# A change to a kernel

A Trainium2 kernel in Tile for eight cores. Each change is traced through the code before it is run; then its result is given, and at the end why.

## The inputs

From the reference program:

~~~python
D_MODEL = 1024
BATCH = 1
SEQ = 512
DEPTH = 2
N_A_LAYERS = DEPTH // 2
N_B_LAYERS = DEPTH - N_A_LAYERS
S5_GROUP = 16
S5_GROUPS = D_MODEL // S5_GROUP
S5_STATE = 64
DT_MIN = 1e-3
DT_MAX = 1e-1
LAMBDA_RE_MAX = -1e-4
HEAD_DIM = 64
N_Q_HEADS = D_MODEL // HEAD_DIM
N_KV_HEADS = 4
Q_PER_KV = N_Q_HEADS // N_KV_HEADS
WINDOW = 128
BLOCK = 128
D_FF = 4 * D_MODEL
NORM_EPS = 1e-5
kernel_name = "yoco_s5_swa_sink_hybrid"
_drawn_inputs = setup_float32
def setup_float32(seed: int = 0) -> dict:
    key = jax.random.key(0)
    ks = jax.random.split(key, 26)
    f32 = jnp.float32
    nrm = lambda k, shape, s: jax.random.normal(k, shape, f32) * s
    G, P, GC, D = S5_GROUPS, S5_STATE, S5_GROUP, D_MODEL
    HQ = N_Q_HEADS * HEAD_DIM
    HKV = N_KV_HEADS * HEAD_DIM
    x = jax.random.normal(ks[0], (BATCH, SEQ, D), f32)
    norm_mix = 1.0 + nrm(ks[1], (DEPTH, D), 0.02)
    norm_mlp = 1.0 + nrm(ks[2], (DEPTH, D), 0.02)
    norm_kv = 1.0 + nrm(ks[3], (D,), 0.02)
    norm_final = 1.0 + nrm(ks[4], (D,), 0.02)
    s5_a_re = -0.5 + nrm(ks[5], (N_A_LAYERS, G, P), 0.01)
    s5_a_im = (jnp.pi * jnp.arange(P, dtype=f32))[None, None, :] + nrm(ks[6], (N_A_LAYERS, G, P), 0.01)
    s5_log_dt = jax.random.uniform(ks[7], (N_A_LAYERS, G), f32, math.log(DT_MIN), math.log(DT_MAX))
    s5_b_re = nrm(ks[8], (N_A_LAYERS, G, P, GC), (2.0 * GC) ** -0.5)
    s5_b_im = nrm(ks[9], (N_A_LAYERS, G, P, GC), (2.0 * GC) ** -0.5)
    s5_c_re = nrm(ks[10], (N_A_LAYERS, G, GC, P), P ** -0.5)
    s5_c_im = nrm(ks[11], (N_A_LAYERS, G, GC, P), P ** -0.5)
    s5_d = nrm(ks[12], (N_A_LAYERS, D), 1.0)
    s5_w_glu = nrm(ks[13], (N_A_LAYERS, D, 2 * D), D ** -0.5)
    s5_b_glu = nrm(ks[14], (N_A_LAYERS, 2 * D), 0.01)
    w_kv = nrm(ks[15], (D, 2 * HKV), D ** -0.5)
    b_kv = nrm(ks[16], (2 * HKV,), 0.01)
    w_q = nrm(ks[17], (N_B_LAYERS, D, HQ), D ** -0.5)
    b_q = nrm(ks[18], (N_B_LAYERS, HQ), 0.01)
    sinks = nrm(ks[19], (N_B_LAYERS, N_Q_HEADS), 0.5)
    w_o = nrm(ks[20], (N_B_LAYERS, HQ, D), HQ ** -0.5)
    b_o = nrm(ks[21], (N_B_LAYERS, D), 0.01)
    w_mlp_in = nrm(ks[22], (DEPTH, D, D_FF), D ** -0.5)
    w_mlp_out = nrm(ks[23], (DEPTH, D_FF, D), D_FF ** -0.5)
    return {"x": x, "norm_mix": norm_mix, "norm_mlp": norm_mlp, "norm_kv": norm_kv,
            "norm_final": norm_final, "s5_a_re": s5_a_re, "s5_a_im": s5_a_im,
            "s5_log_dt": s5_log_dt, "s5_b_re": s5_b_re, "s5_b_im": s5_b_im,
            "s5_c_re": s5_c_re, "s5_c_im": s5_c_im, "s5_d": s5_d, "s5_w_glu": s5_w_glu,
            "s5_b_glu": s5_b_glu, "w_kv": w_kv, "b_kv": b_kv, "w_q": w_q, "b_q": b_q,
            "sinks": sinks, "w_o": w_o, "b_o": b_o, "w_mlp_in": w_mlp_in,
            "w_mlp_out": w_mlp_out}
def setup_float32(seed=0):
    import zlib
    import numpy as np
    out = dict(_drawn_inputs(seed))
    spreads = {}
    factors = {'norm_mix': 6.371,
     'norm_kv': 8.0,
     'norm_final': 8.074,
     's5_a_re': 64.0,
     's5_b_glu': 8.0,
     'b_kv': 46.775,
     'b_q': 8.0,
     'sinks': 64.0,
     'b_o': 46.278}
    for name, (base, spread) in spreads.items():
        noise = np.random.default_rng([zlib.crc32(name.encode()), seed]).standard_normal(out[name].shape)
        drawn = base * np.exp(spread * noise) if base else spread * noise
        out[name] = __import__('jax').numpy.asarray(drawn.astype(out[name].dtype))
    for name, factor in factors.items():
        out[name] = (out[name] * factor).astype(out[name].dtype)
    return out
def setup_inputs():
    return {k: jnp.asarray(v).astype(jnp.bfloat16) for k, v in setup_float32(0).items()}
~~~

## The kernel

This version passes the check below.

~~~python
import numpy as np
import ml_dtypes
import concourse.bass as bass
from concourse import mybir
from concourse.kernels.custom_comms.operand import get_peer_info
from concourse.libnrt import PhysicalAddress, logical_to_physical_core_id
BF = mybir.dt.bfloat16
F32 = mybir.dt.float32
H16 = mybir.dt.float16
ALU = mybir.AluOpType
ACTF = mybir.ActivationFunctionType
AX = mybir.AxisListType
ALL = ("core_a", "core_b", "hbm")
G8 = [list(range(8))]
ENG3 = {mybir.EngineType.PE, mybir.EngineType.DVE, mybir.EngineType.Activation}
MAGIC = 12582912.0
EPS = 1e-5
TWO_PI = 6.2831853
def input_shard_spec():
    return {
        "s5_a_re": (None, ALL, None),
        "s5_a_im": (None, ALL, None),
        "s5_log_dt": (None, ALL),
        "s5_b_re": (None, ALL, None, None),
        "s5_b_im": (None, ALL, None, None),
        "s5_c_re": (None, ALL, None, None),
        "s5_c_im": (None, ALL, None, None),
        "s5_d": (None, ALL),
        "w_mlp_in": (None, None, ALL),
        "w_mlp_out": (None, ALL, None),
    }
def _consts():
    bf = ml_dtypes.bfloat16
    ident = np.eye(128, dtype=np.float32).astype(bf)
    fc = np.zeros((128, 78), np.float32)
    fc[:, 0:9] = np.arange(9)
    fc[:64, 9], fc[64:, 9] = .25, .5
    fc[:64, 10], fc[64:, 10] = .5, .75
    fc[:, 11] = .25
    fc[:64, 12], fc[64:, 12] = 1., -1.
    fc[:, 13] = TWO_PI * fc[:, 12]
    fc[:, 14:78] = np.arange(64)
    i = np.arange(64)[:, None]
    j = np.arange(192)[None, :]
    diff = i + 128 - j
    band = (diff >= 0) & (diff < 128)
    masks = np.zeros((8, 128, 192), np.float32)
    for r in range(8):
        ok = band & (64 * r - 128 + j >= 0)
        m = np.where(ok, 0.0, 1e30)
        masks[r] = np.concatenate([m, m], axis=0)
    return ident, fc, masks.reshape(1024, 192).astype(bf)
def kernel(tc, ins, outs):
    nc = tc.nc
    v_, s_, g_, t_, sy = nc.vector, nc.scalar, nc.gpsimd, nc.tensor, nc.sync
    out = outs[0]
    ident_np, fc_np, mask_np = _consts()
    ident_d = nc.inline_tensor(ident_np, name="c_ident")
    fc_d = nc.inline_tensor(fc_np, name="c_fc")
    mask_d = nc.inline_tensor(mask_np, name="c_mask")
    def bc(ap, axis, n):
        ap = ap.unsqueeze(axis)
        shp = list(ap.shape)
        shp[axis] = n
        return ap.to_broadcast(shp)
    def copyx(eng, o, i):
        if eng is s_:
            s_.copy(o, i)
        else:
            eng.tensor_copy(o, i)
    import contextlib
    with contextlib.ExitStack() as es:
        P = es.enter_context(tc.sbuf_pool(name="main", bufs=1))
        PS = es.enter_context(tc.psum_pool(name="ps", bufs=7))
        PZ = es.enter_context(tc.psum_pool(name="pz", bufs=1))
        def psum(shape, dt=F32, name="ps"):
            return PS.tile(shape, dt, tag="ps", name=name)
        def sb(shape, dt, name, tag=None):
            return P.tile(shape, dt, name=name, tag=tag or name)
        pid_s = sy.partition_id()
        pid_t = t_.partition_id()
        pid_v = v_.partition_id()
        x = ins["x"]
        X1 = sb([128, 4, 1024], BF, "X1", "big")
        ar = sb([16, 128], BF, "ar")
        dr = sb([8, 128], BF, "dr")
        ldt = sb([128, 8], BF, "ldt")
        ident = sb([128, 128], BF, "ident")
        fc = sb([128, 78], F32, "fc")
        Y = sb([128, 2, 8, 16], BF, "Y")
        Cn = sb([128, 2, 2, 64], BF, "Cn")
        sy.dma_start(out=ident[:], in_=ident_d[:, :])
        for i, nm in enumerate(["s5_a_re", "s5_a_im"]):
            sy.dma_start(out=ar[8 * i:8 * i + 8, :].rearrange("g (a p) -> g a p", a=2), in_=bc(ins[nm][0], 1, 2))
        sy.dma_start(out=ldt[:], in_=ins["s5_log_dt"][0].partition_broadcast(128))
        sy.dma_start(out=fc[:], in_=fc_d[:, :])
        xv = x[0].rearrange("(k t u) d -> t k u d", t=2, u=4)
        for i, nm in enumerate(["s5_c_re", "s5_c_im"]):
            sy.dma_start(out=Cn[:, i, :, :], in_=bc(ins[nm][0].rearrange("g c p -> (g c) p"), 1, 2))
        for q in range(2):
            for t2 in range(2):
                sy.dma_start(out=X1[64 * t2:64 * t2 + 64, 2 * q:2 * q + 2, :], in_=xv[t2][:, 2 * q:2 * q + 2, :])
        for i, nm in enumerate(["s5_b_re", "s5_b_im"]):
            for d in range(2):
                g_.dma_start(out=Y[64 * d:64 * d + 64, i, :, :], in_=ins[nm][0].rearrange("g p c -> p g c"))
        sy.dma_start(out=dr[:].rearrange("g (t c) -> g t c", t=8), in_=bc(ins["s5_d"][0].rearrange("(g c) -> g c", c=16), 1, 8))
        gm = sb([128, 128], BF, "gm")
        sy.dma_start(out=gm[:], in_=ins["norm_mix"][0, bass.ds(pid_s * 128, 128)].partition_broadcast(128))
        wglu = sb([128, 8, 2048], BF, "wglu", "W")
        xr = sb([64, 1024], BF, "xr")
        NV = 48
        vec = sb([NV, 128], BF, "vec")
        brow = sb([1, 3600], BF, "brow")
        mask = sb([128, 192], BF, "mask")
        rows = lambda ap: ap.rearrange("(m p) -> m p", p=128)
        small = [
            (xr[:], x[0, bass.ds(pid_s * 64, 64), :]),
            (brow[:, 0:2048], ins["s5_b_glu"][:, :]),
            (vec[8:24, :], ins["norm_mlp"][:, :].rearrange("l (m p) -> (l m) p", p=128)),
            (vec[0:8, :], rows(ins["norm_mix"][1])),
            (vec[24:32, :], rows(ins["norm_kv"][:])),
            (vec[32:40, :], rows(ins["b_o"][0])),
            (vec[40:48, :], rows(ins["norm_final"][:])),
        ]
        late_small = [
            (brow[:, 2048:2560], ins["b_kv"][:].unsqueeze(0)),
            (brow[:, 2560:3584], ins["b_q"][:, :]),
            (brow[:, 3584:3600], ins["sinks"][:, :]),
            (mask[:], mask_d[bass.ds(pid_s * 128, 128), :]),
        ]
        for kc in range(8):
            sy.dma_start(out=wglu[:, kc, :], in_=ins["s5_w_glu"][0, kc * 128:kc * 128 + 128, :])
            if kc < 7:
                sy.dma_start(out=small[kc][0], in_=small[kc][1])
        win, wout = [], []
        win0 = sb([128, 8, 512], BF, "win0")
        def load_in(l, wi, trig=None, qs=(0, 1)):
            for q in qs:
                d = sy.dma_start(out=wi[:, 4 * q:4 * q + 4, :],
                                 in_=ins["w_mlp_in"][l, 512 * q:512 * q + 512, :].rearrange("(a p) f -> p a f", p=128))
                if trig is not None:
                    after(d, trig)
            if qs[0] == 0:
                win.append(wi)
        def load_out(l, wo, trig, qs=(0, 1)):
            for q in qs:
                d = sy.dma_start(out=wo[:, 2 * q:2 * q + 2, :],
                                 in_=ins["w_mlp_out"][l, 256 * q:256 * q + 256, :].rearrange("(a p) f -> p a f", p=128))
                after(d, trig)
            if qs[0] == 0:
                wout.append(wo)
        load_in(0, win0, None, (0,))
        wkv = sb([128, 8, 512], BF, "wkv")
        def load_kv(k0, k1, trig=None):
            d = sy.dma_start(out=wkv[:, k0:k1, :], in_=ins["w_kv"][128 * k0:128 * k1, :].rearrange("(a p) f -> p a f", p=128))
            if trig is not None:
                after(d, trig)
        wq = sb([128, 8, 1024], BF, "wq")
        W2 = sb([128, 16384], BF, "W2", "W")
        wo_ = W2[:, 0:8192].rearrange("p (a f) -> p a f", a=8)
        def after(dma, trig):
            tc.add_manual_dep(dma.ins, trig.ins.name,
                              mybir.DependencyInfo(mybir.DependencyClass.Sync, mybir.DependencyReason.DATA), reason="pace")
        wqr = W2[:, 8192:16384].rearrange("p (a f) -> p a f", a=8)
        def load_q(q, trig):
            after(sy.dma_start(out=wqr[:, 2 * q:2 * q + 2, :],
                               in_=ins["w_q"][0, 256 * q:256 * q + 256, :].rearrange("(a p) f -> p a f", p=128)), trig)
        def load_o(q, trig):
            if True:
                after(sy.dma_start(out=wo_[:, 4 * q:4 * q + 4, :],
                                   in_=ins["w_o"][0, 512 * q:512 * q + 512, :].rearrange("(a p) f -> p a f", p=128)), trig)
        tt = lambda o, a, b, op: v_.tensor_tensor(out=o, in0=a, in1=b, op=op)
        gt = lambda o, a, b, op: g_.tensor_tensor(out=o, in0=a, in1=b, op=op)
        tw = sb([128, 4], F32, "tw")
        preload = lambda i, src, fn: s_.activation(tw[:, i:i + 1], src, fn, scale=0.0)
        ones = sb([128, 128], BF, "ones")
        hones = sb([128, 128], H16, "hones")
        id2 = sb([128, 64], H16, "id2")
        pz = PZ.tile([128, 512], F32, name="pz")
        def warm(n):
            for _ in range(n):
                t_.matmul(pz[:].rearrange("p (a b) -> p a b", a=4), lhsT=ident[:], rhs=bc(ones[:], 1, 4), start=True, stop=True)
        nh = sb([128, 4], F32, "nh")
        qp = sb([128, 1], F32, "qp")
        Az = sb([128, 8, 144], H16, "Az")
        Az2 = sb([128, 8, 128], H16, "Az2")
        Bp = sb([128, 8, 240], H16, "Bp")
        zc = sb([128, 8, 65], H16, "zc")
        zs = sb([128, 8, 65], H16, "zs")
        id16 = sb([128, 128], H16, "id16")
        swp = sb([128, 128], H16, "swp")
        kva = sb([128, 4, 10, 64], H16, "kva")
        s5 = tc.manual_schedule(engines=ENG3 | {mybir.EngineType.Pool})
        s5.__enter__()
        v_.memset(ones[:], 1.0)
        v_.memset(hones[:], 0.0)
        for h in range(2):
            v_.memset(hones[64 * h:64 * h + 64, 64 * h:64 * h + 64], 1.0)
        v_.memset(nh[:], -0.5)
        v_.memset(qp[:], TWO_PI / 4)
        v_.memset(Bp[:, :, 0:112], 0.0)
        v_.memset(Bp[:, :, 128:240], 0.0)
        v_.memset(zc[:, :, 0:1], 0.0)
        r8m = sb([128, 8, 64], F32, "r8m")
        v_.memset(r8m[:, :, 0:1], 0.0)
        v_.memset(zs[:, :, 0:1], 0.0)
        v_.tensor_copy(tw[:, 3:4], ones[:, bass.ds(pid_v, 1)])
        preload(0, ones[:, 0:1], ACTF.Exp)
        hT = sb([128, 8, 64], F32, "hT")
        jv, off, oc = fc[:, 0:9], fc[:, 9:11], fc[:, 11:12]
        sg, sg2, kk = fc[:, 12:13], fc[:, 13:14], fc[:, 14:78]
        dt = sb([128, 8], F32, "dt")
        s_.activation(dt[:], ldt[:], ACTF.Exp)
        pa = psum([128, 16], BF, "pa")
        t_.transpose(pa[:], ar[:], ident[0:16, 0:16])
        t_.matmul(pz[:, 0:16], lhsT=ident[:], rhs=ones[:, bass.ds(pid_t, 16)], start=True, stop=True)
        v_.tensor_copy(id16[:], ident[:])
        for h in range(2):
            v_.tensor_copy(id2[64 * h:64 * h + 64, :], id16[64 * h:64 * h + 64, 64 * h:64 * h + 64])
        v_.tensor_copy(swp[:, 0:64], id16[:, 64:128])
        v_.tensor_copy(swp[:, 64:128], id16[:, 0:64])
        lre = sb([128, 8], F32, "lre")
        aim = sb([128, 8], F32, "aim")
        dsk = sb([128, 8], F32, "dsk")
        red = sb([128, 8], F32, "red")
        f = sb([128, 8], F32, "f")
        f8 = sb([128, 2, 8], F32, "f8")
        mg = sb([128, 160], F32, "mg")
        an = sb([128, 160], F32, "an")
        rn = sb([128, 160], F32, "rn")
        lgj = lambda t: t[:, 0:144].rearrange("p (l g j) -> p l g j", l=2, g=8)
        jb = bc(bc(jv, 1, 2), 2, 8)
        v_.tensor_scalar(out=lre[:], in0=pa[:, 0:8], scalar1=-1e-4, scalar2=None, op0=ALU.min)
        v_.tensor_copy(aim[:], pa[:, 8:16])
        tt(red[:], lre[:], dt[:], ALU.mult)
        v_.scalar_tensor_tensor(out=f[:], in0=aim[:], scalar=0.15915494309189535, in1=dt[:], op0=ALU.mult, op1=ALU.mult)
        v_.tensor_scalar(out=f8[:, 0], in0=f[:], scalar1=8.0, scalar2=None, op0=ALU.mult)
        v_.tensor_scalar(out=f8[:, 1], in0=f8[:, 0], scalar1=MAGIC, scalar2=MAGIC, op0=ALU.add, op1=ALU.subtract)
        tt(f8[:, 0], f8[:, 0], f8[:, 1], ALU.subtract)
        a2 = sb([128, 8, 64], F32, "a2")
        rc = sb([128, 512], F32, "rc")
        rs_ = sb([128, 512], F32, "rs_")
        a2f = a2[:].rearrange("p g k -> p (g k)")
        gt(a2[:], bc(kk, 1, 8), bc(f8[:, 0], 2, 64), ALU.mult)
        tt(lgj(mg), jb, bc(bc(red[:], 1, 2), 3, 9), ALU.mult)
        v_.tensor_copy(mg[:, 144:160].rearrange("p (a g) -> p a g", a=2), bc(red[:], 1, 2))
        s_.activation(mg[:], mg[:], ACTF.Exp)
        preload(1, mg[:, 0:1], ACTF.Sin)
        g_.tensor_copy(r8m[:, :, 1:64], bc(lgj(mg)[:, 0, :, 8], 2, 63))
        ss = sb([128, 4], F32, "ss")
        junk = sb([128, 1024], BF, "junk", "part0")
        def square(u):
            s_.activation(junk[:], X1[:, u, :], ACTF.Square, accum_out=ss[:, u:u + 1])
        tt(lgj(an), jb, bc(bc(f[:], 1, 2), 3, 9), ALU.mult)
        tt(lgj(an), lgj(an), bc(bc(off, 2, 8), 3, 9), ALU.add)
        v_.tensor_scalar(out=an[:, 144:152], in0=f[:], scalar1=0.25, scalar2=None, op0=ALU.add)
        v_.tensor_copy(an[:, 152:160], f[:])
        v_.tensor_scalar(out=rn[:], in0=an[:], scalar1=MAGIC, scalar2=MAGIC, op0=ALU.add, op1=ALU.subtract)
        tt(an[:], an[:], rn[:], ALU.subtract)
        s_.activation(an[:], an[:], ACTF.Sin, scale=TWO_PI)
        ka = sb([128, 6, 8], F32, "ka")
        tt(ka[:, 0], lre[:], lre[:], ALU.mult)
        tt(ka[:, 1], aim[:], aim[:], ALU.mult)
        tt(ka[:, 0], ka[:, 0], ka[:, 1], ALU.add)
        v_.reciprocal(ka[:, 0], ka[:, 0])
        v_.tensor_scalar(out=rs_[:], in0=a2f, scalar1=MAGIC, scalar2=MAGIC, op0=ALU.add, op1=ALU.subtract)
        tt(rs_[:], a2f, rs_[:], ALU.subtract)
        pc = psum([128, 2, 128], BF, "pc")
        for i in range(2):
            t_.transpose(pc[:, i, :], Cn[:, i].rearrange("p a b -> p (a b)"), ident[:])
        pdk = psum([128, 8], BF, "pdk")
        t_.transpose(pdk[:], dr[:], ident[0:8, 0:8])
        CT = sb([128, 2, 8, 16], BF, "CT")
        for u in range(4):
            square(u)
            if u == 0:
                s_.copy(CT[:].rearrange("p a g c -> p a (g c)"), pc[:])
        s_.copy(dsk[:], pdk[:])
        s_.activation(rc[:], rs_[:], ACTF.Abs)
        s_.activation(rs_[:], rs_[:], ACTF.Sin, scale=sg2)
        s_.activation(rc[:], rc[:], ACTF.Sin, scale=-TWO_PI, bias=qp[:])
        L = sb([128, 160], F32, "L")
        tt(L[:], an[:], mg[:], ALU.mult)
        Lv = lgj(L)
        c1, s1 = L[:, 144:152], L[:, 152:160]
        Am = sb([128, 8, 9, 16], H16, "Am")
        At = sb([128, 8, 9, 16], H16, "At")
        stt = v_.scalar_tensor_tensor
        stt(out=ka[:, 1], in0=c1, scalar=-1.0, in1=lre[:], op0=ALU.add, op1=ALU.mult)
        tt(ka[:, 2], s1, aim[:], ALU.mult)
        stt(out=ka[:, 4], in0=c1, scalar=-1.0, in1=aim[:], op0=ALU.add, op1=ALU.mult)
        tt(ka[:, 3], s1, lre[:], ALU.mult)
        tt(ka[:, 1], ka[:, 1], ka[:, 2], ALU.add)
        tt(ka[:, 3], ka[:, 3], ka[:, 4], ALU.subtract)
        stt(out=ka[:, 4], in0=ka[:, 1], scalar=sg, in1=ka[:, 0], op0=ALU.mult, op1=ALU.mult)
        stt(out=ka[:, 5], in0=ka[:, 3], scalar=sg, in1=ka[:, 0], op0=ALU.mult, op1=ALU.mult)
        E = sb([128, 2, 8, 8], F32, "E")
        Et = sb([128, 2, 8, 8], F32, "Et")
        kb = lambda i: bc(bc(ka[:, i], 1, 2), 3, 8)
        Lr = Lv[:, :, :, 7::-1]
        tt(E[:], Lr, kb(4), ALU.mult)
        tt(Et[:], Lr, kb(5), ALU.mult)
        tt(E[:, 0], E[:, 0], Et[:, 1], ALU.add)
        tt(E[:, 1], E[:, 1], Et[:, 0], ALU.subtract)
        VT = sb([128, 8, 8, 16], H16, "VT")
        Vt = sb([128, 8, 8, 16], H16, "Vt", "part3")
        tt(Vt[:], bc(Y[:, 1], 2, 8), bc(E[:, 1], 3, 16), ALU.mult)
        tt(VT[:], bc(Y[:, 0], 2, 8), bc(E[:, 0], 3, 16), ALU.mult)
        tt(VT[:], VT[:], Vt[:], ALU.add)
        rsx = sb([128, 4], F32, "rsx")
        gt(At[:], bc(CT[:, 1], 2, 9), bc(Lv[:, 1], 3, 16), ALU.mult)
        g_.tensor_scalar(out=ss[:], in0=ss[:], scalar1=1.0 / 1024, scalar2=EPS, op0=ALU.mult, op1=ALU.add)
        gt(rsx[:], ss[:], nh[:], ALU.pow)
        gt(Am[:], bc(CT[:, 0], 2, 9), bc(Lv[:, 0], 3, 16), ALU.mult)
        for i in range(10):
            t_.matmul(pz[:].rearrange("p (a b) -> p a b", a=4), lhsT=CT[:, 0].rearrange("p g c -> p (g c)"), rhs=bc(ones[:], 1, 4), start=True, stop=True)
        pv_ = psum([128, 8, 128], H16, "pv")
        for g in range(8):
            t_.transpose(pv_[:, g, :], VT[:, g].rearrange("p t c -> p (t c)"), id16[:])
        V = sb([128, 8, 128], H16, "V")
        for h in range(2):
            s_.copy(V[:, 4 * h:4 * h + 4], pv_[:, 4 * h:4 * h + 4])
        rh = sb([128, 2, 512], H16, "rh")
        s_.copy(rh[:, 0], rc[:])
        s_.copy(rh[:, 1], rs_[:])
        preload(2, rc[:, 0:1], ACTF.Gelu_apprx_tanh)
        warm(4)
        un = sb([128, 8, 4, 16], H16, "un")
        for u in range(4):
            stt(out=un[:, :, u, :], in0=X1[:, u, bass.ds(pid_v * 128, 128)].rearrange("p (g c) -> p g c", c=16),
                scalar=rsx[:, u:u + 1], in1=gm[:].rearrange("p (g c) -> p g c", c=16), op0=ALU.mult, op1=ALU.mult)
        pu = psum([128, 8, 64], H16, "pu")
        for g in range(8):
            for t2 in range(2):
                h = slice(64 * t2, 64 * t2 + 64)
                t_.transpose(pu[h, g, :], un[h, g].rearrange("p u c -> p (u c)"), id16[h, h])
        U = sb([128, 8, 64], H16, "U")
        azv = Az[:].rearrange("p g (j c) -> p g j c", c=16)
        gt(azv[:, 0:4], Am[:, 0:4], At[:, 0:4], ALU.add)
        v_.tensor_copy(U[:], pu[:])
        tt(azv[:, 4:8], Am[:, 4:8], At[:, 4:8], ALU.add)
        Ud = sb([128, 8, 64], H16, "Ud")
        gt(Ud[:], U[:], bc(dsk[:], 2, 64), ALU.mult)
        p1 = psum([128, 8, 64], F32, "p1")
        p2 = psum([128, 8, 64], F32, "p2")
        for g in range(8):
            t_.matmul(p1[:, g, :], lhsT=V[:, g, :], rhs=U[:, g, :], start=True, stop=True)
        for g in range(8):
            t_.matmul(p2[0:64, g, :], lhsT=V[:, g, 64:128], rhs=U[:, g, :], start=True, stop=True)
            t_.matmul(p2[64:128, g, :], lhsT=V[:, g, 0:64], rhs=U[:, g, :], start=True, stop=True)
        v_.tensor_copy(Bp[:, :, 112:128], VT[:, :, 7, :])
        w1 = sb([128, 512], H16, "w1")
        w2 = sb([128, 512], H16, "w2")
        tt(w1[:], p1[:].rearrange("p g k -> p (g k)"), rc[:], ALU.mult)
        tt(w2[:], p2[:].rearrange("p g k -> p (g k)"), rs_[:], ALU.mult)
        tt(w1[:], w1[:], w2[:], ALU.add)
        z = sb([128, 512], H16, "z")
        v_.tensor_tensor_scan(out=z[:], data0=r8m[:].rearrange("p g k -> p (g k)"), data1=w1[:], initial=0.0,
                              op0=ALU.mult, op1=ALU.add)
        tt(zc[:, :, 1:65], z[:].rearrange("p (g k) -> p g k", g=8), rh[:, 0].rearrange("p (g k) -> p g k", g=8), ALU.mult)
        tt(zs[:, :, 1:65], z[:].rearrange("p (g k) -> p g k", g=8), rh[:, 1].rearrange("p (g k) -> p g k", g=8), ALU.mult)
        MT = sb([128, 8, 128], H16, "MT")
        for q in (1, 0):
            ps2 = psum([128, 4, 128], F32, "ps2")
            t_.matmul(ps2[:], lhsT=swp[:], rhs=Az[:, 4 * q:4 * q + 4, 16:144], start=True, stop=True)
            s_.copy(Az2[:, 4 * q:4 * q + 4, :], ps2[:])
            pm = psum([128, 4, 128], F32, "pm")
            for g4 in range(4):
                g = 4 * q + g4
                for tp in range(8):
                    t_.matmul(pm[:, g4, 16 * tp:128], lhsT=Bp[:, g, 112 - 16 * tp:240 - 16 * tp],
                              rhs=Az[:, g, 0:128 - 16 * tp], start=(tp == 0), stop=(tp == 7), skip_group_check=True)
            s_.copy(MT[:, 4 * q:4 * q + 4, :], pm[:])
        py = psum([128, 4, 128], F32, "py")
        terms = [(lambda g: Ud[:, g, :], lambda g: id16[:]), (lambda g: zc[:, g, 0:64], lambda g: Az[:, g, 16:144]),
                 (lambda g: zs[:, g, 0:64], lambda g: Az2[:, g]), (lambda g: U[:, g, :], lambda g: MT[:, g, :])]
        for i, (lt, rt_) in enumerate(terms):
            for g4 in range(4):
                for gh in range(2):
                    g = gh * 4 + g4
                    t_.matmul(py[64 * gh:64 * gh + 64, g4, :], lhsT=lt(g), rhs=rt_(g), start=(i == 0 and g4 == 0), stop=(i == 3),
                              skip_group_check=True)
        yg = sb([128, 8, 4, 16], H16, "yg")
        s_.activation(yg[:].rearrange("p t g c -> p g t c"), py[:].rearrange("p g (t c) -> p g t c", c=16), ACTF.Gelu_apprx_tanh)
        ysb = sb([128, 8, 64], H16, "ysb")
        yv = ysb[:].rearrange("p s (k t) -> p t (s k)", t=8)
        for b in range(2):
            pt = psum([128, 4, 64], H16, f"pt{b}")
            for t in range(4 * b, 4 * b + 4):
                for gh in range(2):
                    h = slice(64 * gh, 64 * gh + 64)
                    t_.transpose(pt[h, t - 4 * b, :], yg[h, t].rearrange("p g c -> p (g c)"), id16[h, h])
            copyx(s_ if b == 0 else v_, yv[:, 4 * b:4 * b + 4, :], pt[:])
        px = psum([128, 8, 64], BF, "px")
        for m in range(8):
            t_.transpose(px[:, m, :], xr[:, 128 * m:128 * m + 128], ident[0:64, 0:64])
        s_.copy(hT[:], px[:])
        pvec = psum([128, NV], BF, "pvec")
        t_.transpose(pvec[:], vec[0:NV, :], ident[0:NV, 0:NV])
        vc = sb([128, NV], F32, "vc")
        s_.copy(vc[:], pvec[:])
        gmix1, gmlp, gkv, bo, gfin = vc[:, 0:8], [vc[:, 8:16], vc[:, 16:24]], vc[:, 24:32], vc[:, 32:40], vc[:, 40:48]
        s5.__exit__(None, None, None)
        ya = sb([128, 8, 64], H16, "ya")
        with tc.collective(replica_groups=G8, shared_outs=[ya[:]], sems=1) as cc:
            n = cc.remote_dma_broadcast_einops(ya[:], ysb[:], remote_sem=cc.sems[0], rearrange="R p S f -> S p R f")
            trig = cc.last_trigger
            cc.wait_inc(cc.sems[0], n, acquire=[ya[:]])
        for _ in range(5):
            t_.matmul(pz[:], lhsT=id16[:], rhs=ysb[:].rearrange("p a b -> p (a b)"), start=True, stop=True)
        load_in(0, win0, trig, (1,))
        load_kv(2, 4, trig)
        sqs = sb([128, 8, 64], BF, "sqs")
        class Stats:
            def __init__(self):
                self.ps = psum([128, 64], F32, "pms")
            def piece(self, m0, m1):
                self.square(m0, m1)
                self.sum(m0, m1)
            def square(self, m0, m1):
                s_.activation(sqs[:, m0:m1], hT[:, m0:m1], ACTF.Square)
            def sum(self, m0, m1):
                for m in range(m0, m1):
                    t_.matmul(self.ps[:], lhsT=ones[:], rhs=sqs[:, m, :], start=(m == 0), stop=(m == 7))
            def done(self):
                ms = P.tile([128, 64], F32, name="ms", tag="ms", bufs=2)
                v_.tensor_scalar(out=ms[:], in0=self.ps[:], scalar1=1.0 / 1024, scalar2=EPS, op0=ALU.mult, op1=ALU.add)
                return ms
        def mlp(l, produce, post, loads=None, late=None, more=lambda i: None, perm=lambda kc: None, mid=lambda trig: None):
            hg = P.tile([128, 4, 2, 64], H16, name=f"hg{l}", tag="hg")
            ag = [P.tile([128, 8, 2, 64], H16, name=f"ag{l}{q}", tag=f"ag{q}") for q in range(4)]
            with tc.collective(replica_groups=G8, shared_outs=[a[:] for a in ag], sems=4) as cc:
                for q in range(4):
                    produce(q)
                    tt(hg[:, q], hT[:, 2 * q:2 * q + 2, :], bc(gmlp[l][:, 2 * q:2 * q + 2], 2, 64), ALU.mult)
                    n = cc.remote_dma_broadcast_einops(ag[q][:], hg[:, q], remote_sem=cc.sems[q], repeat="R p k f -> S p R k f")
                    cc.wait_inc(cc.sems[q], n, acquire=[ag[q][:]])
                    if q == 2:
                        trig = cc.last_trigger
            if loads:
                loads(trig, cc.last_trigger)
            st = Stats()
            for q in range(4):
                st.square(2 * q, 2 * q + 2)
            if l == 0:
                preload(3, sqs[:, 7, 0:1], ACTF.Sqrt)
            act = [P.tile([128, 512], BF, name=f"act{l}{m}", tag=f"act{m}") for m in range(4)]
            pu_ = [psum([128, 512], F32, f"up{l}{m}") for m in range(4)]
            for q in range(4):
                order = [(k, m) for k in range(2) for m in range(4)] if q < 3 else [(k, m) for m in range(4) for k in range(2)]
                for k, m in order:
                    t_.matmul(pu_[m][:].rearrange("p (r t) -> p r t", r=8), lhsT=win[l][:, 2 * q + k, 128 * m:128 * m + 128],
                              rhs=ag[q][:, :, k, :], start=(q == 0 and k == 0), stop=(q == 3 and k == 1))
            man = tc.manual_schedule(engines=ENG3)
            man.__enter__()
            rms = sb([128, 64], F32, f"rms{l}")
            for m in range(4):
                rl = P.tile([128, 512], H16, name="rl", tag="rl", bufs=2)
                s_.activation(rl[:], pu_[m][:], ACTF.Relu)
                tt(act[m][:], rl[:], rl[:], ALU.mult)
            st.sum(0, 8)
            blocks = ((0, 3), (3, 5), (5, 7), (7, 8))
            part = [P.tile([128, b1 - b0, 512], BF, name=f"part{l}{b0}", tag=f"part{b0}") for b0, b1 in blocks]
            red_ = [P.tile([128, 8, b1 - b0, 64], BF, name=f"red{l}{b0}", tag=f"red{b0}") for b0, b1 in blocks]
            with tc.collective(replica_groups=G8, shared_outs=[r[:] for r in red_], sems=4) as cc:
                for n2, (b0, b1) in enumerate(blocks):
                    for n in range(b0, b1):
                        for c0, c1 in ((0, 512),) if n < 7 else ((0, 256), (256, 512)):
                            pd = psum([128, c1 - c0], F32, "pd")
                            for m in range(4):
                                t_.matmul(pd[:], lhsT=wout[l][:, m, 128 * n:128 * n + 128], rhs=act[m][:, c0:c1], start=(m == 0), stop=(m == 3))
                            copyx(s_ if n % 2 and c1 != 256 else v_, part[n2][:, n - b0, c0:c1], pd[:])
                        perm(n)
                        if n == 0:
                            v_.reciprocal(rms[:], st.done()[:])
                    k = cc.remote_dma_broadcast_einops(red_[n2][:], part[n2][:], remote_sem=cc.sems[n2],
                                                       rearrange="R p n (S t) -> S p R n t")
                    cc.wait_inc(cc.sems[n2], k, acquire=[red_[n2][:]])
                    if n2 == 0:
                        mid(cc.last_trigger)
                trig = cc.last_trigger
            if late:
                late(trig)
            psm = {}
            def total(*pieces):
                m0, m1 = blocks[pieces[0]][0], blocks[pieces[-1]][1]
                psm[m0] = psum([128, m1 - m0, 64], F32, "psm")
                for n2 in pieces:
                    b0, b1 = blocks[n2]
                    for r in range(8):
                        t_.matmul(psm[m0][:, b0 - m0:b1 - m0], lhsT=ident[:], rhs=red_[n2][:, r], start=(r == 0), stop=(r == 7))
            def apply(m0, m1):
                tm = P.tile([128, m1 - m0, 64], F32, name="tm", tag="tm", bufs=2)
                tt(tm[:], psm[m0][:], bc(rms[:], 1, m1 - m0), ALU.mult)
                tt(hT[:, m0:m1, :], hT[:, m0:m1, :], tm[:], ALU.add)
                post[0](m0, m1)
            total(0, 1)
            total(2)
            apply(0, 5)
            post[1](0, 5)
            apply(5, 7)
            total(3)
            more(0)
            apply(7, 8)
            post[1](5, 7)
            more(1)
            post[1](7, 8)
            man.__exit__(None, None, None)
        th = sb([128, 8, 64], F32, "th")
        def glu(q):
            sl = slice(2 * q, 2 * q + 2)
            pgat = psum([128, 2, 64], F32, "pgat")
            pval = psum([128, 2, 64], F32, "pval")
            for pp, off in ((pgat, 1024), (pval, 0)):
                for i in range(2):
                    c = off + 128 * (2 * q + i)
                    t_.matmul(pp[:, i, :], lhsT=brow[0:1, c:c + 128], rhs=ones[0:1, 0:64], start=(i == 0), stop=False, skip_group_check=True)
                for i in range(2):
                    c = off + 128 * (2 * q + i)
                    for kc in range(8):
                        t_.matmul(pp[:, i, :], lhsT=wglu[:, kc, c:c + 128], rhs=ya[:, kc, :],
                                  start=False, stop=(kc == 7), skip_group_check=True)
            s_.activation(th[:, sl], pgat[:], ACTF.Tanh, scale=0.5)
            v_.scalar_tensor_tensor(out=th[:, sl], in0=th[:, sl], scalar=1.0, in1=pval[:], op0=ALU.add, op1=ALU.mult)
            v_.scalar_tensor_tensor(out=hT[:, sl], in0=th[:, sl], scalar=0.5, in1=hT[:, sl], op0=ALU.mult, op1=ALU.add)
        hk = sb([128, 8, 64], H16, "hk")
        hq = sb([128, 8, 64], H16, "hq")
        at = {}
        def kv_scale(m0, m1):
            tt(hk[:, m0:m1], hT[:, m0:m1], bc(gkv[:, m0:m1], 2, 64), ALU.mult)
            if m0 == 0:
                at["st"] = Stats()
                at["pk"] = psum([128, 4, 64], F32, "pk")
            at["st"].square(m0, m1)
        def kv_mm(m0, m1):
            pk = at["pk"]
            for kc in range(m0, m1):
                for m in range(4):
                    t_.matmul(pk[:, m, :], lhsT=wkv[:, kc, 128 * m:128 * m + 128], rhs=hk[:, kc, :],
                              start=(m == 0 and kc == 0), stop=False, skip_group_check=True)
            at["st"].sum(m0, m1)
        def q_hn(m0, m1):
            sl = slice(m0, m1)
            tt(hq[:, sl], hT[:, sl], bc(gmix1[:, sl], 2, 64), ALU.mult)
        def q_kc(kc):
            if kc == 0:
                at["pq"] = psum([128, 2, 4, 64], F32, "pq")
            for m in range(8):
                t_.matmul(at["pq"][:, m // 4, m % 4, :], lhsT=wq[:, kc, 128 * m:128 * m + 128], rhs=hq[:, kc, :],
                          start=(m == 0 and kc == 0), stop=False, skip_group_check=True)
        def q_more(i):
            if i == 0:
                q_hn(0, 4)
            else:
                for kc in range(2):
                    q_kc(kc)
        bq = sb([1, 8, 128], BF, "bq")
        pair = lambda ap: ap.rearrange("p (a r m d) -> p a m r d", a=2, r=2, m=4)
        unpair = lambda ap: ap.rearrange("p (a m r d) -> p a m r d", a=2, r=2, m=4)
        m8 = sb([128, 8, 194], BF, "m8")
        def mid_loads(trig, last):
            load_out(0, sb([128, 4, 1024], BF, "wout0"), trig)
            for q in range(4):
                load_q(q, trig)
            for o, i in late_small:
                after(sy.dma_start(out=o, in_=i), trig)
            load_kv(0, 2, trig)
            load_kv(4, 6, trig)
            for kc in range(2):
                after(g_.tensor_copy(unpair(wq[:, kc, :]), pair(wqr[:, kc, :])), last)
        def late_work(trig):
            load_o(0, trig)
            psk = psum([128, 8], F32, "psk")
            for h in range(2):
                t_.matmul(psk[64 * h:64 * h + 64, :], lhsT=ones[0:1, 0:64],
                          rhs=brow[0:1, 3584:3600].rearrange("o (m r) -> r o m", r=2)[h], start=True, stop=True)
            g_.tensor_copy(m8[:, :, 0:192], bc(mask[:], 1, 8))
            g_.memset(m8[:, :, 193:194], 1e30)
            s_.mul(m8[:, :, 192], psk[:], -1.0)
            s_.copy(unpair(bq[:].rearrange("p m d -> p (m d)")), pair(brow[:, 2560:3584]))
        def perm_q(n):
            if n < 6:
                copyx(v_ if n % 2 else s_, unpair(wq[:, n + 2, :]), pair(wqr[:, n + 2, :]))
        mlp(0, glu, (kv_scale, kv_mm), mid_loads, late_work, q_more, perm_q,
            lambda trig: load_kv(6, 8, trig))
        pk = at["pk"]
        man = tc.manual_schedule(engines=ENG3)
        man.__enter__()
        ms = at["st"].done()
        rt = sb([128, 64], F32, "rt")
        s_.activation(rt[:], ms[:], ACTF.Sqrt)
        irs = sb([1, 64], H16, "irs")
        s_.copy(irs[:], rt[0:1, :])
        rs = sb([128, 64], F32, "rs")
        v_.reciprocal(rs[:], rt[:])
        for m in range(4):
            t_.matmul(pk[:, m, :], lhsT=brow[0:1, 2048 + 128 * m:2176 + 128 * m], rhs=irs[:], start=False, stop=True, skip_group_check=True)
        kvm = sb([128, 4, 64], H16, "kvm")
        tt(kvm[:], pk[:], bc(rs[:], 1, 4), ALU.mult)
        g_.memset(kva[:, :, 0:2, :], 0.0)
        with tc.collective(replica_groups=G8, shared_outs=[kva[:]], sems=1) as cc:
            n = cc.remote_dma_broadcast_einops(kva[:, :, 2:10, :], kvm[:], remote_sem=cc.sems[0], repeat="R p m f -> S p m R f")
            trig = cc.last_trigger
            cc.wait_inc(cc.sems[0], n, acquire=[kva[:]])
        load_o(1, trig)
        load_in(1, W2[:, 8192:12288].rearrange("p (a f) -> p a f", a=8), trig)
        load_out(1, W2[:, 12288:16384].rearrange("p (a f) -> p a f", a=4), trig)
        preload(1, rt[:, 0:1], ACTF.Exp)
        qT = sb([128, 2, 4, 64], H16, "qT")
        q_hn(4, 8)
        for kc in range(2, 8):
            q_kc(kc)
        pq = at["pq"]
        for m in range(8):
            t_.matmul(pq[:, m // 4, m % 4, :], lhsT=bq[0:1, m, :], rhs=irs[:], start=False, stop=True, skip_group_check=True)
        kw = sb([128, 2, 3, 64], H16, "kw")
        psc, nm, pr, dn, dg = {}, {}, {}, {}, {}
        vw1 = sb([128, 2, 128], H16, "vw1")
        vw2 = sb([128, 2, 128], H16, "vw2")
        def scores(jj):
            for c, j in ((0, 2 * jj), (0, 2 * jj + 1), (1, 2 * jj), (1, 2 * jj + 1)):
                hh = slice(64 * (j % 2), 64 * (j % 2) + 64)
                t_.matmul(psc[j][:, c, 0:192], lhsT=qT[hh, j // 2, 2 * c:2 * c + 2, :].rearrange("p a t -> p (a t)"),
                          rhs=kw[hh, j // 2].rearrange("p s t -> p (s t)"), start=False, stop=True, skip_group_check=True)
        def smax(j):
            nm[j] = sb([128, 2], F32, f"nm{j}")
            v_.tensor_reduce(out=nm[j][:], in_=psc[j][:], axis=AX.X, op=ALU.min)
            pr[j] = sb([128, 2, 194], H16, f"pr{j}")
            dn[j] = sb([128, 2], F32, f"dn{j}")
            for c in range(2):
                s_.activation(pr[j][:, c, :], psc[j][:, c, :], ACTF.Exp, bias=nm[j][:, c:c + 1], scale=-1.0,
                              accum_out=dn[j][:, c:c + 1])
        def snorm(j):
            v_.reciprocal(dn[j][:], dn[j][:])
            dg[j] = sb([128, 2, 64], H16, f"dg{j}")
            gt(dg[j][:], bc(id2[:], 1, 2), bc(dn[j][:], 2, 64), ALU.mult)
        pps, pos, p1s, p2s = {}, {}, {}, {}
        def ptrans(j):
            pp = pps[j] = psum([128, 2, 2, 128], H16, f"pp{j}")
            for c in range(2):
                t_.transpose(pp[:, 0, c, :], pr[j][:, c, 0:128], id16[:])
                t_.transpose(pp[:, 1, c, :], pr[j][:, c, 64:192], id16[:])
        def pcopy(j, eng):
            pp = pps[j]
            p1s[j] = sb([128, 2, 128], H16, f"p1s{j}")
            p2s[j] = sb([128, 2, 128], H16, f"p2s{j}")
            v_.tensor_copy(p1s[j][:], pp[:, 0])
            copyx(eng, p2s[j][64:128], pp[64:128, 1])
        oT = sb([128, 8, 64], H16, "oT")
        def pv(j):
            pos[j] = psum([128, 2, 2, 64], F32, f"po{j}")
            po = pos[j][:, 0]
            vt, vs = j // 2, slice(64 * (j % 2), 64 * (j % 2) + 64)
            for k in range(2):
                for h2 in range(2):
                    hh = slice(64 * h2, 64 * h2 + 64)
                    w, p = (vw1[:, vt, vs], p1s[j][:, :, hh]) if k == 0 else (vw2[64:128, vt, vs], p2s[j][64:128, :, hh])
                    t_.matmul(po[hh], lhsT=w, rhs=p, start=(k == 0), stop=(k == 1), skip_group_check=True)
            t_.matmul(pos[j][:, 1], lhsT=hones[:], rhs=dg[j][:], start=True, stop=True)
        def pvc(j, eng=v_):
            rb = sb([128, 2, 64], F32, f"rb{j}")
            copyx(eng, rb[:], pos[j][:, 1])
            tt(oT[:, 2 * j:2 * j + 2, :], pos[j][:, 0], rb[:], ALU.mult)
        for j in range(4):
            psc[j] = psum([128, 2, 194], F32, f"sc{j}")
            t_.matmul(psc[j][:].rearrange("p c k -> p (c k)"), lhsT=ident[:], rhs=m8[:, 2 * j:2 * j + 2, :].rearrange("p c k -> p (c k)"),
                      start=True, stop=False, skip_group_check=True)
        for jj in range(2):
            stt(out=qT[:, jj], in0=pq[:, jj], scalar=-0.125, in1=bc(rs[:], 1, 4), op0=ALU.mult, op1=ALU.mult)
        v_.tensor_copy(kw[:], kva[:, 0:2, bass.ds(pid_v, 3), :])
        for jj in range(2):
            scores(jj)
        pvt = psum([128, 2, 2, 128], H16, "pvt")
        for vt in range(2):
            t_.transpose(pvt[:, vt, 0, :], kva[:, 2 + vt, bass.ds(pid_t, 2), :].rearrange("p s j -> p (s j)"), id16[:])
            t_.transpose(pvt[:, vt, 1, :], kva[:, 2 + vt, bass.ds(pid_t + 1, 2), :].rearrange("p s j -> p (s j)"), id16[:])
        warm(4)
        smax(0)
        smax(1)
        v_.tensor_copy(vw1[:], pvt[:, :, 0, :])
        v_.tensor_copy(vw2[64:128], pvt[64:128, :, 1, :])
        ptrans(0)
        warm(1)
        smax(2)
        snorm(0)
        pcopy(0, s_)
        ptrans(1)
        pv(0)
        smax(3)
        snorm(1)
        pcopy(1, s_)
        pvc(0)
        ptrans(2)
        pv(1)
        snorm(2)
        pcopy(2, s_)
        pvc(1)
        ptrans(3)
        pv(2)
        snorm(3)
        pcopy(3, s_)
        pvc(2)
        warm(1)
        pv(3)
        pvc(3, s_)
        hb = sb([128, 8, 64], F32, "hb", "th")
        g_.tensor_tensor(out=hb[:], in0=hT[:], in1=bc(bo, 2, 64), op=ALU.add)
        preload(2, dn[3][:, 0:1], ACTF.Sqrt)
        man.__exit__(None, None, None)
        def oproj(q):
            po2 = psum([128, 2, 64], F32, "po2")
            for i in range(2):
                n = 2 * q + i
                for x_, m in enumerate(range(8)):
                    t_.matmul(po2[:, i, :], lhsT=wo_[:, m, 128 * n:128 * n + 128], rhs=oT[:, m, :], start=(x_ == 0), stop=(x_ == 7))
            tt(hT[:, 2 * q:2 * q + 2], hb[:, 2 * q:2 * q + 2], po2[:], ALU.add)
        hf = sb([128, 8, 64], H16, "hf")
        fin = {}
        def fin_scale(m0, m1):
            s_.activation(sqs[:, m0:m1], hT[:, m0:m1], ACTF.Square)
            tt(hf[:, m0:m1], hT[:, m0:m1], bc(gfin[:, m0:m1], 2, 64), ALU.mult)
        def fin_mm(m0, m1):
            if m0 == 0:
                fin["pfs"] = [psum([128, 1], F32, f"pfs{h}") for h in range(2)]
                fin["pf"] = [psum([128, 4, 128], H16, f"pf{h}") for h in range(2)]
            for m in range(m0, m1):
                for h in range(2):
                    t_.matmul(fin["pfs"][h][64 * h:64 * h + 64, :], lhsT=sqs[:, m, :], rhs=ones[:, 0:1], start=(m == 0), stop=(m == 7))
                h = m // 4
                t_.transpose(fin["pf"][h][64 * h:64 * h + 64, m % 4, :], hf[:, m, :], id16[:])
        og = sb([128, 8, 512], BF, "og", "big")
        mlp(1, oproj, (fin_scale, fin_mm), lambda trig, last: after(g_.memset(og[:], 0.0), last))
        rf = sb([128, 1], F32, "rf")
        for h in range(2):
            hh = slice(64 * h, 64 * h + 64)
            v_.tensor_scalar(out=rf[hh, :], in0=fin["pfs"][h][hh, :], scalar1=1.0 / 1024, scalar2=EPS, op0=ALU.mult, op1=ALU.add)
        s_.activation(rf[:], rf[:], ACTF.Sqrt)
        v_.reciprocal(rf[:], rf[:])
        of = sb([128, 512], BF, "of")
        for h in range(2):
            hh = slice(64 * h, 64 * h + 64)
            src = fin["pf"][h][hh].rearrange("p a b -> p (a b)")
            if h == 0:
                v_.tensor_scalar(out=of[hh], in0=src, scalar1=rf[hh], scalar2=None, op0=ALU.mult)
            else:
                s_.mul(of[hh], src, rf[hh])
        with tc.collective(replica_groups=G8, shared_outs=[og[:]], sems=4) as cc:
            for arm in tc.SwitchCoreId([mybir.EngineType.Pool]):
                rank = arm.logical % 8
                pa = lambda r: PhysicalAddress.from_phys(logical_to_physical_core_id(arm.logical - rank + r, arm.node_id_4), node_id=arm.node_id_4)
                to = get_peer_info(arm.pa, pa(0))
                for i in range(4):
                    sl = slice(32 * i, 32 * i + 32)
                    cc.remote_dma(og[sl, rank], of[sl], remote_sem=cc.sems[i], pid=to.peer_pid, routing_id=to.peer_routing_id,
                                  dma_engine_mask=to.peer_dma_mask)
                if rank == 0:
                    n = sum(get_peer_info(pa(r), pa(0)).peer_dma_mask.bit_count() for r in range(8))
                    for i in range(4):
                        cc.wait_inc(cc.sems[i], n, acquire=[og[32 * i:32 * i + 32]])
        for i in range(4):
            h, t0 = i // 2, 32 * (i % 2)
            (s_ if i % 2 else sy).dma_start(out=out[0].rearrange("(s t) f -> t s f", t=64)[t0:t0 + 32, :, 512 * h:512 * h + 512],
                                            in_=og[32 * i:32 * i + 32])
~~~

## The check

Each version is built for the chip and then run in the instruction-level simulator with its race detector on. The run must end, and the outputs must be finite and agree with the reference within bounds. A version can fail by a data race, a semaphore race, a deadlock, NaN or inf, wrong values, a read of memory that it has not written, or a refusal by the build. The simulator fills memory that was never written with NaN and refuses most reads of bytes that still belong to an earlier tile. Tile gives a tile its slot at its first write; tiles of one tag take their slots in the order in which the code first writes them, while other ready work may be reordered; a deadlock over slots is found when the kernel is built. The race detector takes semaphore waits and drains, with what follows from them, as order. Queue order serves between TensorE's matmuls and transposes, except in the row-tile case below; on another engine it does not order a compute instruction's write after an earlier compute instruction's read, whatever the distance. It also counts as data races, when nothing orders them, two engines on one PSUM bank and 32-partition quadrant, reads included; two matmuls from different row tiles of one tiling mode into one bank and quadrant; and two Pool instructions in which different Q7 cores both read or both write the same 16 partitions, the cores being counted from each operand's start partition. A wait on an engine's compute instruction covers its earlier compute instructions. Most reads of SBUF or PSUM bytes last written under another tensor's name are refused, padding included.

## Change 1, to the kernel above

~~~diff
--- before.py
+++ after.py
@@ -182,6 +182,7 @@
                 t_.matmul(pz[:].rearrange("p (a b) -> p a b", a=4), lhsT=ident[:], rhs=bc(ones[:], 1, 4), start=True, stop=True)
         nh = sb([128, 4], F32, "nh")
         qp = sb([128, 1], F32, "qp")
+        epst = sb([128, 1], F32, "epst")
         Az = sb([128, 8, 144], H16, "Az")
         Az2 = sb([128, 8, 128], H16, "Az2")
         Bp = sb([128, 8, 240], H16, "Bp")
@@ -198,6 +199,7 @@
             v_.memset(hones[64 * h:64 * h + 64, 64 * h:64 * h + 64], 1.0)
         v_.memset(nh[:], -0.5)
         v_.memset(qp[:], TWO_PI / 4)
+        v_.memset(epst[:], EPS)
         v_.memset(Bp[:, :, 0:112], 0.0)
         v_.memset(Bp[:, :, 128:240], 0.0)
         v_.memset(zc[:, :, 0:1], 0.0)
@@ -443,7 +445,7 @@
             for q in range(4):
                 st.square(2 * q, 2 * q + 2)
             if l == 0:
-                preload(3, sqs[:, 7, 0:1], ACTF.Sqrt)
+                preload(3, sqs[:, 7, 0:1], ACTF.Ln)
             act = [P.tile([128, 512], BF, name=f"act{l}{m}", tag=f"act{m}") for m in range(4)]
             pu_ = [psum([128, 512], F32, f"up{l}{m}") for m in range(4)]
             for q in range(4):
@@ -463,12 +465,22 @@
             part = [P.tile([128, b1 - b0, 512], BF, name=f"part{l}{b0}", tag=f"part{b0}") for b0, b1 in blocks]
             red_ = [P.tile([128, 8, b1 - b0, 64], BF, name=f"red{l}{b0}", tag=f"red{b0}") for b0, b1 in blocks]
             with tc.collective(replica_groups=G8, shared_outs=[r[:] for r in red_], sems=4) as cc:
+                def down(pd, n, m, c0, c1):
+                    t_.matmul(pd[:], lhsT=wout[l][:, m, 128 * n:128 * n + 128], rhs=act[m][:, c0:c1], start=(m == 0), stop=(m == 3))
+                first = [psum([128, 512], F32, "pd") for n in range(2)]
+                for ms_ in ((0, 1), (2,), (3,)):
+                    for n in range(2):
+                        for m in ms_:
+                            down(first[n], n, m, 0, 512)
                 for n2, (b0, b1) in enumerate(blocks):
                     for n in range(b0, b1):
                         for c0, c1 in ((0, 512),) if n < 7 else ((0, 256), (256, 512)):
-                            pd = psum([128, c1 - c0], F32, "pd")
-                            for m in range(4):
-                                t_.matmul(pd[:], lhsT=wout[l][:, m, 128 * n:128 * n + 128], rhs=act[m][:, c0:c1], start=(m == 0), stop=(m == 3))
+                            if n < 2:
+                                pd = first[n]
+                            else:
+                                pd = psum([128, c1 - c0], F32, "pd")
+                                for m in range(4):
+                                    down(pd, n, m, c0, c1)
                             copyx(s_ if n % 2 and c1 != 256 else v_, part[n2][:, n - b0, c0:c1], pd[:])
                         perm(n)
                         if n == 0:
@@ -489,22 +501,29 @@
                     b0, b1 = blocks[n2]
                     for r in range(8):
                         t_.matmul(psm[m0][:, b0 - m0:b1 - m0], lhsT=ident[:], rhs=red_[n2][:, r], start=(r == 0), stop=(r == 7))
-            def apply(m0, m1):
-                tm = P.tile([128, m1 - m0, 64], F32, name="tm", tag="tm", bufs=2)
-                tt(tm[:], psm[m0][:], bc(rms[:], 1, m1 - m0), ALU.mult)
-                tt(hT[:, m0:m1, :], hT[:, m0:m1, :], tm[:], ALU.add)
-                post[0](m0, m1)
+            tms = {}
+            def scale(m0, m1):
+                tms[m0] = P.tile([128, m1 - m0, 64], F32, name=f"tm{m0}", tag=f"tm{m0}")
+                tt(tms[m0][:], psm[m0][:], bc(rms[:], 1, m1 - m0), ALU.mult)
+            def add(m0, m1):
+                tt(hT[:, m0:m1, :], hT[:, m0:m1, :], tms[m0][:], ALU.add)
             total(0, 1)
             total(2)
-            apply(0, 5)
+            scale(0, 5)
+            scale(5, 7)
+            add(0, 5)
+            add(5, 7)
+            total(3)
+            post[0](0, 5)
+            scale(7, 8)
+            post[0](5, 7)
+            add(7, 8)
+            post[0](7, 8)
+            more(0)
             post[1](0, 5)
-            apply(5, 7)
-            total(3)
-            more(0)
-            apply(7, 8)
             post[1](5, 7)
+            post[1](7, 8)
             more(1)
-            post[1](7, 8)
             man.__exit__(None, None, None)
         th = sb([128, 8, 64], F32, "th")
         def glu(q):
@@ -539,9 +558,9 @@
                     t_.matmul(pk[:, m, :], lhsT=wkv[:, kc, 128 * m:128 * m + 128], rhs=hk[:, kc, :],
                               start=(m == 0 and kc == 0), stop=False, skip_group_check=True)
             at["st"].sum(m0, m1)
-        def q_hn(m0, m1):
+        def q_hn(m0, m1, f=tt):
             sl = slice(m0, m1)
-            tt(hq[:, sl], hT[:, sl], bc(gmix1[:, sl], 2, 64), ALU.mult)
+            f(hq[:, sl], hT[:, sl], bc(gmix1[:, sl], 2, 64), ALU.mult)
         def q_kc(kc):
             if kc == 0:
                 at["pq"] = psum([128, 2, 4, 64], F32, "pq")
@@ -550,7 +569,7 @@
                           start=(m == 0 and kc == 0), stop=False, skip_group_check=True)
         def q_more(i):
             if i == 0:
-                q_hn(0, 4)
+                q_hn(0, 4, gt)
             else:
                 for kc in range(2):
                     q_kc(kc)
@@ -586,13 +605,12 @@
         pk = at["pk"]
         man = tc.manual_schedule(engines=ENG3)
         man.__enter__()
-        ms = at["st"].done()
-        rt = sb([128, 64], F32, "rt")
-        s_.activation(rt[:], ms[:], ACTF.Sqrt)
+        lms = sb([128, 64], F32, "lms")
+        s_.activation(lms[:], at["st"].ps[:], ACTF.Ln, scale=1.0 / 1024, bias=epst[:])
         irs = sb([1, 64], H16, "irs")
-        s_.copy(irs[:], rt[0:1, :])
+        s_.activation(irs[:], lms[0:1, :], ACTF.Exp, scale=0.5)
         rs = sb([128, 64], F32, "rs")
-        v_.reciprocal(rs[:], rt[:])
+        s_.activation(rs[:], lms[:], ACTF.Exp, scale=-0.5)
         for m in range(4):
             t_.matmul(pk[:, m, :], lhsT=brow[0:1, 2048 + 128 * m:2176 + 128 * m], rhs=irs[:], start=False, stop=True, skip_group_check=True)
         kvm = sb([128, 4, 64], H16, "kvm")
@@ -605,7 +623,6 @@
         load_o(1, trig)
         load_in(1, W2[:, 8192:12288].rearrange("p (a f) -> p a f", a=8), trig)
         load_out(1, W2[:, 12288:16384].rearrange("p (a f) -> p a f", a=4), trig)
-        preload(1, rt[:, 0:1], ACTF.Exp)
         qT = sb([128, 2, 4, 64], H16, "qT")
         q_hn(4, 8)
         for kc in range(2, 8):
@@ -705,7 +722,6 @@
         pvc(3, s_)
         hb = sb([128, 8, 64], F32, "hb", "th")
         g_.tensor_tensor(out=hb[:], in0=hT[:], in1=bc(bo, 2, 64), op=ALU.add)
-        preload(2, dn[3][:, 0:1], ACTF.Sqrt)
         man.__exit__(None, None, None)
         def oproj(q):
             po2 = psum([128, 2, 64], F32, "po2")
@@ -733,9 +749,8 @@
         rf = sb([128, 1], F32, "rf")
         for h in range(2):
             hh = slice(64 * h, 64 * h + 64)
-            v_.tensor_scalar(out=rf[hh, :], in0=fin["pfs"][h][hh, :], scalar1=1.0 / 1024, scalar2=EPS, op0=ALU.mult, op1=ALU.add)
-        s_.activation(rf[:], rf[:], ACTF.Sqrt)
-        v_.reciprocal(rf[:], rf[:])
+            s_.activation(rf[hh, :], fin["pfs"][h][hh, :], ACTF.Ln, scale=1.0 / 1024, bias=epst[hh, :])
+        s_.activation(rf[:], rf[:], ACTF.Exp, scale=-0.5)
         of = sb([128, 512], BF, "of")
         for h in range(2):
             hh = slice(64 * h, 64 * h + 64)
~~~

### Trace

1. Hunks in the diff's order.
- `epst`: new [128,1] F32 tile, 4 bytes per partition, memset to EPS on VectorE.
- `preload(3, sqs[:, 7, 0:1], ACTF.Ln)`: the dummy activation into `tw[:, 3:4]` changes from Sqrt to Ln.
- `down`/`first`: two "pd" PSUM tiles opened together, their m-steps interleaved.
- `apply` is split into `scale` and `add`, with tags `tm0`, `tm5`, `tm7`; the tail is reordered.
- `q_hn` takes an op; its first half moves to Pool.
- The kv rms becomes Ln, then Exp with scale 0.5 and -0.5, in `lms`, `irs`, `rs`; `rt` goes.
- Two preloads are removed.
- The final `rf` becomes Ln and Exp on ScalarE.

2. `epst`. It is written by `v_.memset(epst[:], EPS)` inside the first manual schedule. Its readers are the kv Ln and the final Ln, both much later, and Tile inserts that wait. The slices `epst[hh, :]` begin at partitions 0 and 64, the same as `rf[hh, :]` and the PSUM input. A per-partition [P,1] bias is a legal operand of an ACTIVATE.

3. The preload. The definition is `s_.activation(tw[:, i:i + 1], src, fn, scale=0.0)`, with no bias argument. The Trainium skill gives `func(scale * in + bias)` for an ACTIVATE. For Exp, Sin, Gelu and Sqrt the argument 0 yields 1, 0, 0 and 0, all finite.

With Ln the argument is `0.0 * sqs + 0`, which is exactly 0. Could something keep it positive? `sqs[:, 7, 0]` is a finite square, and the factor 0.0 removes its value. No `epst` is passed to `preload`. So ln(0) is minus infinity, on all 128 partitions, written into the F32 column `tw[:, 3:4]`.

On the chip the table sends ±0 to a special result of the function, whose value for Ln the Trainium skill does not say; mathematically it is minus infinity.

4. Is that column read? `tw[:, 3:4]` was written earlier by `v_.tensor_copy(tw[:, 3:4], ones[...])`, and no printed line reads `tw`. The infinity therefore never reaches `out`. It is nevertheless the result of an executed instruction, an infinity on the way. The call runs once on every core, under `if l == 0`.

5. PSUM slots for `first`. There are seven slots with tag "ps". At the first `down` call the order of first writes is `pu_[0..3]` (4), `st.ps` (1), `first[0]`, `first[1]`: 4 + 1 + 2 = 7. The next one, `pd` for n = 2, needs a release. `pu_[0]` ends with its Relu, issued earlier, so a slot comes free with no dependence on n = 2. No cycle arises.

In the interleave each tile gets m = 0,1, then 2, then 3; `start=(m == 0)` and `stop=(m == 3)` remain one each. The two tiles lie in separate banks, so one start cannot clear the other's bits. Trips n = 0 and 1 copy `first[n]` over (0, 512); n = 2 uses a fresh tile with four steps; n = 7 uses two 256-wide tiles. All eight columns are produced.

6. `st.done()` is still called at n = 0, after `st.sum(0, 8)` issued before the downs. `rms` is written before `scale(0, 5)` reads it.

7. The tail. `psm[0]` is [128,5,64] from pieces 0 and 1, `psm[5]` is [128,2,64], `psm[7]` is [128,1,64]. `scale(0,5)` and `scale(5,7)` come after their totals, `scale(7,8)` after `total(3)`. Each `add` follows its own `scale`, and each `post[0]` follows its `add`. The first `post[0]` has m0 = 0, so `at["st"]` and `at["pk"]` exist before `kv_mm`.

Layer 0 slots at the peak: three `psm`, `pk`, the stats tile and `pq`, six. Layer 1: three `psm`, two `pfs`, two `pf`, seven. Both fit. The `tm` tags hold 1280 + 512 + 256 bytes where two buffers of 1280 stood, so space does not grow there.

8. `sqs` in layer 0 is rewritten by `kv_scale` after `st.sum(0, 8)` read it; Tile tracks that write after read. Does `square(5,7)` before `sum(0,5)` disturb anything? The column slices 5:7 and 0:5 are disjoint.

9. `q_hn(0, 4, gt)`. The operands are `hT` and `gmix1`, a view of `vc`, both in SBUF, and the output `hq` is in SBUF, so Pool touches no PSUM. All start at partition 0 and span 128, so each Q7 core keeps its own 16 partitions. `q_kc(0)` and `q_kc(1)` wait on this write through Tile. The default `f=tt` is bound after `tt` is defined.

10. The kv rms. `at["st"].ps` is a sum of squares; scaled by 1/1024 with `epst` added it is strictly positive, so this Ln is finite. Exp(0.5·ln) is the rms and Exp(-0.5·ln) its reciprocal, the same quantities as before. ScalarE may read PSUM. The deleted preloads were the last printed users of `rt` and wrote only `tw`, so no value depended on them.

11. The final `rf`. Both halves are written by Ln before the in-place Exp, and the input is again positive through EPS.

12. Weighing. Slots, orders, operands and the new arithmetic close. The one fault is the Ln preload at argument zero, certain on every schedule and in the first mlp. What remains uncertain is whether an infinity in an otherwise unread scratch column is counted. The check names NaN or inf among its failures, and this one arises in an executed instruction, so the forecast is a failure by infinity at that preload.

Verdict before the run: it produces NaN or inf (chance of passing: 22 in 100).

### Result

The version produced NaN or inf.

~~~text
concourse.bass_interp.WorkerFailure: Worker process crashed during simulation: 1 (exit code 1), 2 (exit code 1), 3 (exit code 1), 4 (exit code 1), 5 (exit code 1), 6 (exit code 1), 7 (exit code 1), 8 (exit code 1)
Worker 1 raised bass_rust.NonfiniteError: dt.bfloat16@sqs_541_set+448:[[512, 128], [1, 1]]_acted has 128 nonfinite elements, 100%
(The other workers' errors are in this exception's `raised`, and on stderr.)
~~~

## Trying a fix

Step 3 found it: +448 in sqs is 7 * 64, the source sqs[:, 7, 0:1] of the Ln preload, and the 128 nonfinite elements are its partitions. The argument needs a positive bias; epst supplies it here, leaving the other preloads alone.

~~~diff
--- before.py
+++ after.py
@@ -446,5 +446,5 @@
                 st.square(2 * q, 2 * q + 2)
             if l == 0:
-                preload(3, sqs[:, 7, 0:1], ACTF.Ln)
+                s_.activation(tw[:, 3:4], sqs[:, 7, 0:1], ACTF.Ln, scale=0.0, bias=epst[:])
             act = [P.tile([128, 512], BF, name=f"act{l}{m}", tag=f"act{m}") for m in range(4)]
             pu_ = [psum([128, 512], F32, f"up{l}{m}") for m in range(4)]
~~~

The argument becomes EPS, so the dummy result is about -11.5, finite on all 128 partitions. The epst tile is memset long before and already serves as a bias elsewhere; no tile, slot or semaphore count is added. The two other Ln calls have positive arguments. What remains is a fault in the reordered tail or the Pool multiply that the stop in layer 0 hid, which the trace makes unlikely. Chance of passing: 88 in 100.

The patched version passed the check.

The run confirms that a positive bias on that preload removes the non-finite result, and the rest of the change then passes the check; the patched version was not run on a chip. The patch cures the fault and gives up no part of the change: Ln is still the preloaded function. It adds a read of `epst`, written far earlier. No other printed Ln has an argument of 0, so no other place needs mending.

## Why change 1 failed

What decides is the ACTIVATE's own formula, `func(scale * in + bias)` on the Trainium skill's ScalarE page: a scale of 0.0 removes the data, and the bias alone is then the argument. Before the change the function was Sqrt, which is 0 there.

On a chip only the checker objects: `tw[:, 3:4]` is read by no printed line, so the infinity reaches no output (not run).

The trace in hindsight. Step 3 decided it, with step 4 rightly placing the infinity in a scratch column that nothing reads. The result settles the doubt in step 12: an activation's infinity in an unread column does count. Step 5 leaves out the glu tiles written earlier under the same tag, yet those are released before, so its 4 + 1 + 2 = 7 first writes recount. Step 7's six and seven recount too, and its 1280 + 512 + 256 = 2048 bytes stand against 2560. Step 10 is wrong in one detail: of the two deleted preloads only `preload(1, rt[:, 0:1], ACTF.Exp)` used `rt`, while the other read `dn[3]`; both wrote only `tw`, so its conclusion stands. The PSUM and ordering steps, 5 to 9, are borne out by the patched version, which keeps those lines and passes.

To carry over. When a dummy activation that loads a table changes its function, work out `func(scale * in + bias)` for it: with scale 0.0 and no bias, Ln gets 0 and yields minus infinity, which this simulator refuses even in an unread column.
